# A change to a kernel

A Trainium2 kernel in Tile. Each change is traced through the code before it is run; then its result is given, and at the end why.

## The inputs

From the reference program:

~~~python
D_MODEL = 2048
BATCH = 1
SEQ = 512
DEPTH = 1
D_MIX = D_MODEL
ROPE_THETA = 10000.0
RMS_EPS = 1e-6
NEG_INF = -1e30
TINY = 1e-30
Q_BLOCK = 128
WIDTH_A = D_MIX // 2
HEAD_DIM_A = 128
N_HEADS_A = WIDTH_A // HEAD_DIM_A
N_KV_A = 2
GROUP_A = N_HEADS_A // N_KV_A
KV_A = N_KV_A * HEAD_DIM_A
CMP_BLOCK = 32
CMP_STRIDE = 16
CMP_HIDDEN = 256
SEL_BLOCK = 64
SEL_TOPK = 16
SEL_Q_CHUNK = 32
WIN_A = 512
FORCE_SCORE = 1e4
WIDTH_B = D_MIX - WIDTH_A
HEAD_DIM_B = 64
N_HEADS_B = WIDTH_B // HEAD_DIM_B
N_KV_B = 2
GROUP_B = N_HEADS_B // N_KV_B
KV_B = N_KV_B * HEAD_DIM_B
WIN_B = 128
IN_SIZES = (WIDTH_A, KV_A, KV_A, KV_A, KV_A, KV_A, KV_A, WIDTH_A, 3 * N_HEADS_A,
            WIDTH_B, KV_B, KV_B, WIDTH_B)
D_IN = 2 * WIDTH_A + 6 * KV_A + 3 * N_HEADS_A + 2 * WIDTH_B + 2 * KV_B
kernel_name = 'nsa_swa_sink_hybrid_block'
_drawn_inputs = setup_inputs
def setup_inputs(seed: int = 0) -> dict:
    key = jax.random.key(seed)
    ks = jax.random.split(key, 12)
    def nrm(k, shape, scale):
        return jax.random.normal(k, shape, jnp.float32) * scale
    flat_in = CMP_BLOCK * HEAD_DIM_A
    return {
        'x': nrm(ks[0], (BATCH, SEQ, D_MODEL), 1.0),
        'w_in': nrm(ks[1], (DEPTH, D_MODEL, D_IN), D_MODEL ** -0.5),
        'cmp_k_w1': nrm(ks[2], (DEPTH, flat_in, CMP_HIDDEN), flat_in ** -0.5),
        'cmp_k_w2': nrm(ks[3], (DEPTH, CMP_HIDDEN, HEAD_DIM_A), CMP_HIDDEN ** -0.5),
        'cmp_v_w1': nrm(ks[4], (DEPTH, flat_in, CMP_HIDDEN), flat_in ** -0.5),
        'cmp_v_w2': nrm(ks[5], (DEPTH, CMP_HIDDEN, HEAD_DIM_A), CMP_HIDDEN ** -0.5),
        'cmp_k_pos': nrm(ks[6], (DEPTH, CMP_BLOCK, HEAD_DIM_A), 0.1),
        'cmp_v_pos': nrm(ks[7], (DEPTH, CMP_BLOCK, HEAD_DIM_A), 0.1),
        'sinks': nrm(ks[8], (DEPTH, N_HEADS_B), 1.0),
        'w_out': nrm(ks[9], (DEPTH, D_MIX, D_MODEL), D_MIX ** -0.5),
        'norm_g': 1.0 + nrm(ks[10], (DEPTH, D_MODEL), 0.01),
        'final_g': 1.0 + nrm(ks[11], (D_MODEL,), 0.01),
    }
def setup_inputs(seed=0):
    import zlib
    import numpy as np
    out = dict(_drawn_inputs(seed))
    spreads = {}
    factors = {'cmp_k_w1': 2.782,
     'cmp_k_w2': 2.803,
     'cmp_k_pos': 8.0,
     'cmp_v_pos': 12.824,
     'sinks': 36.586,
     'norm_g': 8.0,
     'final_g': 33.758}
    for name, (base, spread) in spreads.items():
        noise = np.random.default_rng([zlib.crc32(name.encode()), seed]).standard_normal(out[name].shape)
        drawn = base * np.exp(spread * noise) if base else spread * noise
        out[name] = __import__('jax').numpy.asarray(drawn.astype(out[name].dtype))
    for name, factor in factors.items():
        out[name] = (out[name] * factor).astype(out[name].dtype)
    return out
~~~

## The kernel

This version passes the check below. Parts that the changes do not touch are left out, as marked.

~~~python
from contextlib import ExitStack, contextmanager, nullcontext
import numpy as np
import concourse.bass as bass
import concourse.tile as tile
from concourse import mybir
from concourse.masks import make_identity
from concourse._compat import with_exitstack
F32 = mybir.dt.float32
F32R = mybir.dt.float32r
AF = mybir.ActivationFunctionType
ALU = mybir.AluOpType
AX = mybir.AxisListType
PSUM = bass.MemoryType.PSUM
P = 128
S = 512
D = 2048
KT = D // P
NQ = S // P
EPS = 1e-6
TINY = 1e-30
NEG = -1e30
# ... lines 22 to 33 stand in the diff
        return tc.tile_pool(name=name, bufs=bufs, side=side)
    const = ctx.enter_context(sb("const"))
    wp = ctx.enter_context(sb("wp", bufs=3))
    ident = const.tile([P, P], F32, name="ident")
    make_identity(nc, ident)
    tab = const.tile([P, TAB_W], F32, name="tab")
    dmask = tab[:, 0:512]
    cmask = tab[:, 512:512 + NQ * CMP]
    bmask = tab[:, 512 + NQ * CMP:768 + NQ * CMP]
    small = const.tile([P, 8], F32, name="small")
    rstd, eps = small[:, 0:NQ], small[:, NQ:NQ + 1]
    rstdb = const.tile([P, S], F32, name="rstdb")
    gates = const.tile([P, NQ, 24], F32, name="gates")
    gt = const.tile([P, KT + 1], F32, name="gt")
    rowvalid = gt[:, KT:KT + 1]
    def dram(name, *shape):
        return tc.dram_tile(list(shape), F32, name=name)
    Kd = dram("Kd", 2, P, CMP + 1024)
    Vd = dram("Vd", 2, P, NQ - 1, 2, P)
    wd = dram("wd", 2, P, KT // 2, 256)
    yd = [dram(f"yd{h}", P, S) for h in range(16)]
    yw = [dram(f"yw{h}", 2, P, S) for h in range(6)]
    dve.memset(eps, EPS)
    act.activation(rstd[:, 0:1], eps, AF.Copy)
    last = {}
    raws = [0]
    def weights(tag):
        return (wk if tag == "raw3" else wp).tile([P, 1024], F32, name="raw", tag=tag, bufs=1)
# ... lines 62 to 69 stand in the diff
        return rw
    def load_unit(src, width, opening=False, place=EVEN, after=None, after_lo=None, loaded=None):
        rw = loaded or raw()
        hi, lo = words(place)
        if loaded is None:
            last["dma"] = (nc.scalar if opening else nc.sync).dma_start(rw[:, :width], src).ins
        if opening:
            dve.tensor_copy(hi[:, :width], rw[:, :width])
        else:
            with tc.issue_after(after) if after else nullcontext():
                last["hi"] = act.activation(hi[:, :width], rw[:, :width], AF.Copy).ins
        with tc.issue_after(after_lo) if after_lo else nullcontext():
            last["lo"] = dve.tensor_tensor(out=lo[:, :width], in0=rw[:, :width], in1=hi[:, :width].bitcast(F32),
                                           op=ALU.subtract).ins
        return hi, lo
    edge = ctx.enter_context(sb("edge", side="right"))
    edge.tile([P, 8], F32, name="edge")
    yp = ctx.enter_context(sb("yp", side="right"))
    xstack = ctx.enter_context(ExitStack())
    xpool = ctx.enter_context(sb("xpool", side="right"))
    xh = xpool.tile([P, KT, S], F32R, name="xh")
    xl = xpool.tile([P, KT, S], F32R, name="xl")
# ... lines 92 to 96 left out
    recent = {}
    def mm3(ps, ah, al, bh, bl, first, last, go_on=False):
        pe.matmul(ps, ah, bh, start=first, stop=False, skip_group_check=go_on)
        pe.matmul(ps, ah, bl, start=False, stop=False, skip_group_check=go_on)
        recent["mm"] = pe.matmul(ps, al, bh, start=False, stop=last, skip_group_check=go_on).ins
    flat = xh.rearrange("p k s -> p (k s)")
    def step(bank, still, moving):
        with tc.issue_after(recent["mm"]):
            recent["mm"] = pe.matmul(bank[:, 0:256], still, moving, start=True, stop=True).ins
# ... lines 106 to 108 left out
        last["rope"] = dve.tensor_tensor(out=t2[64:128], in0=ps[0:64], in1=sin[0:64], op=ALU.mult).ins
# ... lines 110 to 113 left out
    psp = ctx.enter_context(tc.tile_pool(name="psp", bufs=2, space=PSUM, side="right"))
# ... lines 115 to 117 left out
    def load_x(k):
        xr = tmp("xr")
# ... lines 120 to 135 left out
    def bank(i):
        if i >= 6:
            return psp.tile([P, 512], F32, name="pj", tag="pj")
        return ps0.tile([P, 512], F32, name=f"bank{i}", tag=f"bank{i}")
# ... lines 140 to 142 left out
    still = s0.tile([P, P], mybir.dt.bfloat16, name="still")
# ... lines 144 to 148 left out
    for k in range(KT):
        if k == 0:
            hi, lo = load_unit(w0[:, 0, 0:512], 512, opening=True)
            xr = load_x(k)
        else:
            xr = load_x(k)
# ... lines 155 to 164 left out
    act.activation(rstdb, psr, AF.Sqrt, bias=eps, scale=1.0 / D)
# ... lines 166 to 176 left out
    even = [x.rearrange("p (m e) s -> p e m s", e=2)[:, 0, :, 0:256].bitcast(F32) for x in (xh, xl)]
    pu = [yp.tile([P, 4, 256], F32R, name=f"pu{j}", tag=f"yp{j}") for j in range(8)]
    qw = [qf.tile([P, 8, 256], F32R, name=f"qw{e}") for e in range(2)]
    xf = {}
# ... lines 181 to 185 left out
        for nm, k, hs in (("12", 2 * m + 1, H0), ("21", 2 * m, H1), ("22", 2 * m + 1, H1), ("w", 2 * m, H0)):
            xf[nm, m] = (xh[:, k, hs], xl[:, k, hs])
    def proj(src, parity=None, jobs=None, place=None):
        ps = place() if place else psp.tile([P, S], F32, name="pj", tag="pj")
        ready = []
        ks = list(range(KT))
        if parity is not None:
            ks = list(range(parity, KT, 2)) + list(range(1 - parity, KT, 2))
# ... lines 194 to 207 left out
        act.activation(st, zr, AF.Tanh, scale=0.5)
        dve.scalar_tensor_tensor(out=st, in0=st, scalar=1.0, in1=zr, op0=ALU.add, op1=ALU.mult)
        return st
    def q_rope(ps, cos, sin, t1=None):
        if t1 is None:
            t1 = wk.tile([P, S], F32, name="t1", tag="t1", bufs=1)
        t2 = wk.tile([P, S], F32, name="t2", tag="t2", bufs=1)
# ... lines 215 to 219 left out
    def q_split(t1, engine=pool):
        qh = wk.tile([P, S], F32R, name="qh", tag="qh", bufs=1)
        ql = wk.tile([P, S], F32R, name="ql", tag="ql", bufs=1)
        last["qh"] = act.activation(qh, t1, AF.Copy).ins
        engine.tensor_tensor(out=ql, in0=t1, in1=qh.bitcast(F32), op=ALU.subtract)
        return qh, ql
    def y_pair(j):
        pair = yp.tile([P, 2, S], F32, name=f"yp{j}", tag=f"yp{j}")
        yt[2 * j], yt[2 * j + 1] = pair[:, 0, :], pair[:, 1, :]
    def finish(h, op, st):
        dst = yt[h] if yt[h] is not None else st
        dve.scalar_tensor_tensor(out=dst, in0=op, scalar=0.5, in1=st, op0=ALU.mult, op1=ALU.mult)
        if yt[h] is None:
            (pool if h < 6 else nc.sync).dma_start(yd[h], st)
    psB = ExitStack()
    pst = psB.enter_context(tc.tile_pool(name="pstB", bufs=2, space=PSUM, side="left"))
    psob = psB.enter_context(tc.tile_pool(name="psob", bufs=1, space=PSUM, side="left"))
    psb = ExitStack()
    pssb = psb.enter_context(tc.tile_pool(name="pssB", bufs=2, space=PSUM, side="right"))
    wks = ctx.enter_context(ExitStack())
    wk = wks.enter_context(sb("wk", bufs=2))
    wk.tile([P, 32], F32, name="space", tag="space", bufs=1)
    wbs = ExitStack()
# ... lines 243 to 253 stand in the diff
    KBH = wb.tile([P, 2, S], F32R, name="KBH")
    KBL = wb.tile([P, 2, S], F32R, name="KBL")
    VB = wb.tile([P, NQ, 2, P], F32R, name="VB")
    def build_k(t1, g):
        kd = wb.tile([P, S], F32, name="kd", tag="kd")
        for half in range(2):
            for v in range(2):
                d = half * 64 + v * 32
                r = half * 64 + g * 32
                act.activation(kd[d:d + 32], t1[r:r + 32], AF.Copy)
        act.activation(KBH[:, g, :], kd, AF.Copy)
        pool.tensor_tensor(out=KBL[:, g, :], in0=kd, in1=KBH[:, g, :].bitcast(F32), op=ALU.subtract)
    def build_v():
        vv = vbf.rearrange("p t (g d) -> p t g d", g=2)
        act.activation(VB[:, :, :, 0:64], vv, AF.Copy)
        pool.tensor_tensor(out=VB[:, :, :, 64:128], in0=vv, in1=VB[:, :, :, 0:64].bitcast(F32), op=ALU.subtract)
    def qb_evac(ps, i):
        t1 = q_rope(ps, cosB, sinB)
# ... lines 272 to 286 left out
    def softmax_b(i, q2):
# ... lines 288 to 291 left out
        for part in range(2):
            sums = wk.tile([P, 3, 2, 2], F32, name="sums", tag="sums")
            mn, dn, ex = sums[:, 0], sums[:, 1], sums[:, 2]
            for e in range(2):
# ... lines 296 to 305 left out
                for v in range(2):
                    dve.tensor_tensor_reduce(out=tt[:, v, 0:n], in0=sp[:, v, 0:n], in1=bmask[:, 256 - n:256],
                                             scale=-SCALE_B, scalar=1e38, op0=ALU.add, op1=ALU.min,
# ... lines 309 to 325 left out
    def attn_b(i, tts, st):
        g = i // 4
        op = psob.tile([P, NQ, 2, P], F32, name="opb", tag="opb")
        for kt in (0, 2, 3, 1):
            tp = pst.tile([P, S], F32, name="tp", tag="tp")
# ... lines 331 to 337 left out
            ph, pl = [p.rearrange("p (q v c) -> p q v c", v=2, c=P) for p in split_pt(tp[:, 0:n])]
            for a in ((0, 1) if kt == 1 else (0,)):
                at = slice(a, a + (1 if kt == 1 else nsl))
                ot = slice(kt + at.start, kt + at.stop)
                pe.matmul(op[:, ot], VB[:, kt, g, :], ph[:, at], start=kt in (0, 2), stop=False)
                pe.matmul(op[:, ot], VB[:, kt, g, :], pl[:, at], start=False, stop=kt == 1)
        ob = wb.tile([P, S], F32, name="ob", tag="ob")
        oc = ob.rearrange("p (q c) -> p q c", c=P)
        for v in range(2):
            hs = slice(v * 64, v * 64 + 64)
            act.activation(oc[hs], op[64:128, :, v, :], AF.Copy)
            dve.tensor_tensor(out=oc[hs], in0=op[0:64, :, v, :], in1=oc[hs], op=ALU.add)
        finish(i, ob, st)
        if i < 6:
            store_words(i, st, ob.bitcast(F32R))
    def store_words(h, y, hi):
        act.activation(hi, y, AF.Copy)
        pool.dma_start(yw[h][0], hi.bitcast(F32))
        less = wk.tile([P, S], F32R, name="less", tag="xr", bufs=1)
        act.activation(less, hi.bitcast(F32), AF.Copy, scale=-1.0)
# ... lines 358 to 373 stand in the diff
        with tc.issue_after(last["lo"]), tc.issue_after(last["hi"]):
            act.activation(xr[:, 1, :], xr[:, 1, :], AF.Copy, scale=go)
            dve.tensor_tensor(out=a21, in0=a11, in1=a21, op=ALU.subtract)
            dve.scalar_tensor_tensor(out=a11, in0=a11, scalar=ge, in1=a12, op0=ALU.mult, op1=ALU.subtract)
            dve.scalar_tensor_tensor(out=a12, in0=a21, scalar=ge, in1=a12, op0=ALU.mult, op1=ALU.subtract)
            dve.tensor_tensor(out=a22, in0=a22, in1=a12, op=ALU.add)
            for (hi, lo), src, scale in zip(words, (a11, a12, a21, a22), (1.0, -1.0, ge, 1.0)):
                act.activation(hi, src, AF.Copy, scale=scale)
                dve.scalar_tensor_tensor(out=lo, in0=src, scalar=scale, in1=hi.bitcast(F32), op0=ALU.mult,
# ... lines 383 to 398 stand in the diff
    q2 = qb_evac(acc0[2], 0)
    build_k(kb1, 0)
    vt = wk.tile([P, S], F32, name="vt", tag="t1", bufs=1)
    dve.tensor_tensor(out=vt, in0=acc0[1], in1=rstdb, op=ALU.mult)
    tp = pst.tile([P, S], F32, name="tp", tag="tp")
    for t in range(NQ):
        pe.transpose(tp[:, t * P:t * P + P], vt[:, t * P:t * P + P], ident)
    act.activation(vbf.rearrange("p a b -> p (a b)"), tp, AF.Copy)
    build_v()
    sts = [z_evac(acc0[3])]
    qn = qb_evac(q1, 1)
    sts.append(z_evac(z1))
    xr = None
    for i in range(8):
# ... lines 413 to 416 left out
        if 0 < i < 7:
            xr = rows(i - 1)
            sts.append(z_evac(proj(wz[8 + i + 1])))
        if i + 2 < 8:
            spare = (lambda: psob.tile([P, 2, S], F32, name="opb", tag="opb")[:, 0]) if i == 0 else None
            qn = qb_evac(proj(wz[i + 2], place=spare), i + 2)
        if i == 6:
            nc.sync.dma_start(cosA, rope[:, 0, :])
            nc.sync.dma_start(sinA, rope[:, 1, :])
# ... lines 426 to 432 stand in the diff
            attn_b(i, tts, sts[i])
        else:
            with tc.issue_after(recent["mm"]):
                attn_b(i, tts, sts[i])
    wbs.close()
    psB.close()
    psb.close()
    kvstack = xstack.enter_context(ExitStack())
    kv = kvstack.enter_context(sb("kvA", side="right"))
    VH, VL = [kv.tile([P, NQ - 1, 2, P], F32R, name=f"V{e}") for e in "HL"]
    VF = kv.tile([P, 2, 2, 256], F32, name="VF")
    VC = [kv.tile([P, P], F32R, name=f"VC{g}") for g in range(2)]
    ahead = ExitStack()
    quarters = [ahead.enter_context(sb(f"ahead{e}", side="right")).tile([P, 1024], F32, name=f"ahead{e}") for e in range(2)]
# ... lines 447 to 468 stand in the diff
        return ps1[i // 4].tile([P, S], F32, name=f"bank{i}", tag=f"bank{i}")
    cw2s = pp.tile([P, 2, 2, P], F32, name="cw2s")
    E2 = pp.tile([P, 64], F32, name="E2")
    pos = pp.tile([P, 2, 32], F32, name="pos")
    nc.sync.dma_start(cw2s, cw2)
    nc.sync.dma_start(E2, e2)
    nc.sync.dma_start(pos, cpos)
# ... lines 476 to 484 stand in the diff
        return split_hi
    def unit(raw):
        hi, lo = words(STILL)
        split(hi, lo, raw)
        return hi, lo
    def prod(bank, u, op, new):
        for m in range(8):
            cs = slice(m * P, m * P + P)
            ah, al = xf[op, m]
            mm3(bank, u[0][:, cs], u[1][:, cs], ah, al, new and m == 0, m == 7, not new)
    tags = ["raw3", "raw0", "raw1", "raw2"]
    turns = []
    added = []
    def load_quarter(src, tag, quarter):
        t = weights(tag)
        last["dma"] = last["quarter"] = nc.sync.dma_start(t, src[quarter]).ins
        return t
    def run(hooks, name):
        for job in hooks.get(name, ()):
            job()
    def seven(i, early=(), done=None, hooks=None, extra=None, final=False, apart=False):
        src = wq[i]
        early = list(early)
# ... lines 508 to 519 left out
            qv = wk.tile([P, S], F32, name="t1", tag="t1", bufs=1)
# ... lines 521 to 547 left out
        if not final:
            u2 = unit(x3)
            prod(pb[:, H0], u2, "21", False)
            half = act.activation(zr[:, H1], pb[:, H0], AF.Copy).ins
# ... lines 552 to 588 left out
    def turn(v, out=None, engine=None):
        t2 = wk.tile([P, S], F32, name="t2", tag="t2", bufs=1)
        for a, b in ((0, 64), (64, 0)):
            dve.tensor_tensor(out=t2[a:a + 64], in0=v[b:b + 64], in1=sinA[b:b + 64], op=ALU.mult)
        dve.tensor_tensor(out=v, in0=v, in1=cosA, op=ALU.mult)
        if out is None:
            last["turn"] = (engine or dve).tensor_tensor(out=v, in0=v, in1=t2, op=ALU.add).ins
        else:
            dve.tensor_tensor(out=out, in0=by_block(v), in1=by_block(t2), op=ALU.add)
    def by_block(v):
        return v.rearrange("p (b j) -> p j b", j=16)
    def pair(h, hooks=None, extra=None):
        def q_done(qv):
            turn(qv, engine=pool if h < 6 else dve)
            return q_split(qv, pool if h < 6 else dve)
        qq, zr = seven(2 + h, done=q_done, hooks=hooks, extra=extra, final=h == 7)
        last["jj"] = dve.tensor_tensor(out=zr, in0=zr, in1=rstdb, op=ALU.mult).ins
        def silu():
            st = wk.tile([P, S], F32, name="st", tag="st")
            act.activation(st, zr, AF.Tanh, scale=0.5)
# ... lines 609 to 637 stand in the diff
        return a1
    def compress_hidden(a1, hp):
        for i in range(2):
            pe.matmul(hp[:, i * 64:i * 64 + 64], a1[:, i * P:(i + 1) * P], E2, start=True, stop=True)
        th = pp.tile([P, P], F32, name="th0", tag="th0")
        act.activation(th, hp[:, 0:P], AF.Tanh, scale=0.5)
        sl = pp.tile([P, 2, 64], F32, name="sl", tag="sl")
        dve.scalar_tensor_tensor(out=sl.rearrange("p a b -> p (a b)"), in0=th, scalar=1.0, in1=hp[:, 0:P],
                                 op0=ALU.add, op1=ALU.mult)
        return sl
    def compressed_keys(acc):
        sl = compress_hidden(acc, bank(5))
        kcp = bank(5)
        for i in range(2):
            pe.matmul(kcp[:, 0:64], cw2s[:, 0, i, :], sl[:, i, :], start=i == 0, stop=i == 1)
        kct = pp.tile([P, 64], F32, name="kct")
        act.activation(kct, kcp[:, 0:64], AF.Copy, scale=0.5)
        k0, k1 = [pp.tile([P, 2, CMP], F32R, name=f"k{g}w") for g in range(2)]
        for g, (h, l) in enumerate(((k0[:, 0], k0[:, 1]), (k1[:, 0], k1[:, 1]))):
            src = kct[:, g * 32:g * 32 + 32]
            act.activation(h, src, AF.Copy)
            dve.tensor_tensor(out=l, in0=src, in1=h.bitcast(F32), op=ALU.subtract)
        for e in range(2):
            pool.dma_start(Kd[e, :, 0:CMP], k1[:, e].bitcast(F32))
        return k0
# ... lines 663 to 677 left out
    def key_words(v, g, w):
        if not g:
            views = [k[:, CMP:].rearrange("p (t w c) -> p w t c", w=2, c=P)[:, w] for k in (KH, KL)]
        else:
            tiles = [wk.tile([P, S], F32R, name="k1", tag="ph"), wk.tile([P, S], F32R, name="k1", tag="pl")]
# ... lines 683 to 690 left out
    def fifth(n):
        return pp.tile([P, 1056], F32, name="raw5", tag=f"kvt{n}")[:, 0:1024]
    def sums(t, src, first, other):
        last["dma"] = nc.sync.dma_start(t, src[first]).ins
        pool.dma_start(t, src[other], accum_op=ALU.add)
    def fifth_sum(g):
        if ready:
            return ready.pop()
        t = fifth(1)
        sums(t, wq[1 - g], 0, 2)
        return t
    def keys(g, hooks, early=()):
        def one(v):
            turn(v)
            key_words(v, g, 0)
        zr = seven(1 - g, early, done=one, hooks=hooks, extra=lambda: fifth_sum(g), apart=g == 0)[1]
        def other():
            turn(zr)
# ... lines 709 to 791 stand in the diff
    KH, KL = [kv.tile([P, CMP + 1056], F32R, name=f"K{e}")[:, 0:CMP + 1024] for e in "HL"]
    for e, k in enumerate((KH, KL)):
        act.activation(k[:, 0:CMP], k0w[:, e].bitcast(F32), AF.Copy)
    sum_of_head = fifth(0)
    def load_sum():
        with tc.issue_after(last["quarter"]):
            sums(sum_of_head, wq[2], 0, 2)
    other = keys(0, {"22": [other, load_sum]})
    head0 = pair(0, {"22": [other]}, lambda: sum_of_head)
    pps.close()
    ps1s.close()
    psl = ctx.enter_context(ExitStack())
    pst = psl.enter_context(tc.tile_pool(name="pst", bufs=2, space=PSUM, side="left"))
# ... lines 805 to 809 left out
    def attn_a(h, qh, ql, st):
# ... lines 811 to 814 left out
        for pair in range(2):
            tt = wa.tile([P, 1792 if pair else 768], F32, name=f"tt{pair}", tag=f"tt{pair}")
            sums = wk.tile([P, 2, 2, 3], F32, name="sums", tag="sums")
            mn, dn = sums[:, 0], sums[:, 1]
            views = []
            off = 0
            for i in range(2):
# ... lines 822 to 834 left out
                dve.tensor_tensor_reduce(out=tc_[:, qt, :], in0=sp[:, 224:256], in1=cmask[:, qt * CMP:(qt + 1) * CMP],
                                         scale=-SCALE_A, scalar=1e38, op0=ALU.add, op1=ALU.min, accum_out=mn[:, i, 0:1])
                for w in range(2):
                    tv = tt[:, off:off + n]
                    last["score", qt] = dve.tensor_tensor_reduce(
                        out=tv.rearrange("p (t c) -> p t c", c=P), in0=blk[:, w],
                        in1=dmask[:, 512 - n:512].rearrange("p (t c) -> p t c", c=P),
                        scale=-SCALE_A, scalar=1e38, op0=ALU.add, op1=ALU.min, accum_out=mn[:, i, 1 + w:2 + w]).ins
# ... lines 843 to 852 left out
            last["gate", pair] = dve.tensor_tensor(
                out=dn, in0=dn, in1=gates[:, 2 * pair:2 * pair + 2, 3 * h:3 * h + 3], op=ALU.mult).ins
# ... lines 855 to 862 left out
            blocks = [(w, kt) for kt in range(nfull) for w in range(2)]
            first = pair == 0
            for bi in range(0, len(blocks), 2):
                tp = pst.tile([P, S], F32, name="tp", tag="tp")
# ... lines 867 to 871 left out
                ph, pl = split_pt(tp)
# ... lines 873 to 879 left out
            tp = pst.tile([P, S], F32, name="tp", tag="tp")
# ... lines 881 to 885 left out
            pd = wk.tile([P, 256], F32, name="pd", tag="pd", bufs=1)
            pcr = wk.tile([P, 256], F32R, name="pcr", tag="pcr", bufs=1)
# ... lines 888 to 928 left out
    psf1 = ctx.enter_context(tc.tile_pool(name="psf1", bufs=2, space=PSUM, side="right"))
    wks.close()
    cmb = ctx.enter_context(sb("cmb", side="right"))
    so = ctx.enter_context(sb("so"))
# ... lines 933 to 944 left out
        last["lo"] = dve.tensor_tensor(out=lo, in0=src, in1=hi.bitcast(F32), op=ALU.subtract).ins
# ... lines 946 to 959 left out
        for nm, src in (("p", a11), ("u", a12), ("q", a21)):
# ... lines 961 to 997 left out
        act.activation(v, v, AF.Copy, scale=rs2[:, t, 1:2])
# ... lines 999 to 1021 left out
        two = [from_pool.tile([P, S], F32, name=tag, tag=tag) for e in range(2)]
        return [two[t // 2][:, t % 2 * 256:t % 2 * 256 + 256] for t in range(NQ)]
    acc = [quarter_banks(psp, "pj"), quarter_banks(psf1, "oa")]
    for c, u, ms in ((0, 0, ()), (0, 1, ()), (0, 2, ()), (1, 0, (0, 1, 2)), (1, 1, (3, 4)), (1, 2, (5, 6)), (0, 3, ()),
                     (1, 3, (7,))):
        hi, lo = load_unit(wo0[:, c, u], 1024, place=MOVING, loaded=first_units.pop(0) if first_units else None, after=last["qh"],
                           after_lo=low_y[11] if (c, u) == (0, 2) else last["turn"])
# ... lines 1029 to 1069 left out
    def halves(raw, to=None):
        hi, lo = to or words(MOVING)
# ... lines 1072 to 1076 left out
    for n in range(1, 4):
        xs.append([late(2 * n - 2 + T) for T in range(2)])
        src = wos[n - 1]
        ba, bb, bx, bc = [as_pair(b) for b in (banks1 if n == 1 else banks(n))]
# ... lines 1081 to 1098 left out
            return wr.tile([P, 1024], F32, name="rw", tag="rw", bufs=2)
# ... lines 1100 to 1112 left out
        def product(bank, units, op, new, ts=(0, 1)):
            for m in range(8):
                hi, lo = units[m // 4]
                cs = slice((m % 4) * 256, (m % 4) * 256 + 256)
                ah, al = ops[op, m]
# ... lines 1118 to 1139 left out
        else:
            ch = [load(chain(), 0, g) for g in range(2)]
            for g in range(2):
                other = load(raw(), 2, g)
# ... lines 1144 to 1183 left out
        else:
# ... lines 1185 to 1191 left out
            def pair():
# ... lines 1193 to 1205 left out
            def mm(*a):
# ... lines 1207 to 1288 left out
def _tables():
    def rope(d):
# ... lines 1291 to 1300 left out
    caus = np.where(j <= p, 0.0, NEG)
    band = np.where(j > p, 0.0, NEG)
    c = np.arange(CMP)[None, :]
    cm = [np.where((16 * c + 31 <= q * P + p) & (c < 31), 0.0, NEG) for q in range(NQ)]
    tabs = np.concatenate([np.zeros((P, 384)), caus] + cm + [band, caus], axis=1).astype(np.float32)
    return np.ascontiguousarray(ro), np.ascontiguousarray(tabs)
def kernel(**inputs):
# ... lines 1308 to 1310 left out
    from concourse.bass_utils import run_bass_kernel_spmd as _run
    a = {k: np.asarray(v) for k, v in inputs.items()}
    x = a["x"][0]
    w = a["w_in"][0].reshape(KT, P, -1).transpose(1, 0, 2)
    wo = a["w_out"][0].reshape(2, 8, P, 4, 512)[::-1].reshape(KT, P, 4, 512)
    def cols(o, n):
        return w[:, :, o:o + n]
    perm = np.concatenate([np.arange(h * 64 + e * 32, h * 64 + e * 32 + 32) for e in range(2) for h in range(2)])
    qb = [cols(3608 + i * P, P)[:, :, perm] for i in range(8)]
# ... lines 1320 to 1336 stand in the diff
        "wo0": wo[ORDER][:, :, 0].reshape(4, 4, P, 2, 256).transpose(2, 3, 0, 1, 4).reshape(P, 2, 4, 1024),
        "wos": wo[:, :, 1:].reshape(2, 4, 2, P, 3, 2, 256).transpose(4, 2, 5, 0, 3, 1, 6).reshape(3, 4, 2, P, 1024),
        "cw1": np.stack([a["cmp_k_w1"][0], a["cmp_v_w1"][0]]).reshape(2, 32, P, 256).transpose(2, 0, 1, 3)
        .reshape(P, 2, 8, 1024),
        "cw2": np.stack([a["cmp_k_w2"][0], a["cmp_v_w2"][0]]).reshape(2, 2, P, P).transpose(2, 0, 1, 3),
        "cpos": np.stack([a["cmp_k_pos"][0], a["cmp_v_pos"][0]]).transpose(2, 0, 1),
        "e2": e2,
        "rope": ro,
        "tabs": tabs,
        "sinks": np.broadcast_to(a["sinks"][0][None, :], (P, 16)),
        "gT": np.concatenate([a["norm_g"][0].reshape(KT, P).T, (np.arange(P)[:, None] >= 31).astype(np.float32)], axis=1),
        "fg": np.broadcast_to(a["final_g"][None, :], (P, D)),
    }
    arrays = {k: np.ascontiguousarray(v) for k, v in arrays.items()}
    nc = _bacc.Bacc("TRN2", target_bir_lowering=False, num_devices=1, dynamic_dma_scratch_size=1024)
    args = [nc.dram_tensor(k, v.shape, _mybir.dt.from_np(v.dtype), kind="ExternalInput").ap() for k, v in arrays.items()]
    out = nc.dram_tensor("out_0", (P, NQ, D), F32, kind="ExternalOutput").ap()
    with _tile.TileContext(nc, schedule_with_timeline_sim=True) as tc:
        hybrid_block(tc, *args, out)
# ... lines 1356 to 1358 left out
~~~

## The check

Each version is built for the chip and then run in the instruction-level simulator with its race detector on. The run must end, and the outputs must be finite and agree with the reference within bounds. A version can fail by a data race, a semaphore race, a deadlock, NaN or inf, wrong values, a read of memory that it has not written, or a refusal by the build. The simulator fills memory that was never written with NaN and refuses most reads of bytes that still belong to an earlier tile. Tile gives a tile its slot at its first write; tiles of one tag take their slots in the order in which the code first writes them, while other ready work may be reordered; a deadlock over slots is found when the kernel is built.

## Change 1, to the kernel above

~~~diff
--- before.py
+++ after.py
@@ -22,12 +22,12 @@
 SCALE_A = 128 ** -0.5
 SCALE_B = 64 ** -0.5
 CMP = 32
-MOVING, EVEN, STILL, BELOW = 0, 16, 32, 48
+MOVING, EVEN, STILL = 0, 16, 32
 WARM = 40
 ORDER = [0, 1, 2, 3, 4, 5, 8, 9, 10, 11, 6, 7, 12, 13, 14, 15]
 TAB_W = 512 + NQ * CMP + 256
 @with_exitstack
-def hybrid_block(ctx, tc, xT, xtm, w0, wv0, wv1, wz, wq, wo0, wos, cw1, cw2, cpos, e2, rope, tabs, sinks, gT, fg, out):
+def hybrid_block(ctx, tc, xT, xtm, w0, wv, wg, wz, wq, wo0, wos, cw1, cw2, cpos, e2, rope, tabs, sinks, gT, fg, out):
     nc = tc.nc
     pe, act, dve, pool = nc.tensor, nc.scalar, nc.vector, nc.gpsimd
     def sb(name, bufs=1, side=None):
@@ -62,8 +62,8 @@
     def raw():
         raws[0] += 1
         return weights(f"raw{raws[0] % 3}")
-    def words(place):
-        return [wp.tile([P, 1088], F32R, name=nm, tag=nm)[:, place:place + 1024] for nm in ("whi", "wlo")]
+    def words(place, width=1024):
+        return [wp.tile([P, 1088], F32R, name=nm, tag=nm)[:, place:place + width] for nm in ("whi", "wlo")]
     def load_raw(src, width=1024):
         rw = raw()
         last["dma"] = nc.sync.dma_start(rw[:, :width], src).ins
@@ -243,11 +243,11 @@
     wb = wbs.enter_context(sb("wb"))
     rb = wbs.enter_context(sb("rb"))
     def split_pt(tp):
-        ph, pl = [wk.tile([P, S], F32R, name=nm, tag=nm)[:, 0:tp.shape[-1]] for nm in ("ph", "pl")]
+        ph, pl = [wk.tile([P, 576], F32R, name=nm, tag=nm)[:, 0:tp.shape[-1]] for nm in ("ph", "pl")]
         act.activation(ph, tp, AF.Copy)
         dve.tensor_tensor(out=pl, in0=tp, in1=ph.bitcast(F32), op=ALU.subtract)
         return ph, pl
-    vbf = wb.tile([P, NQ, P], F32, name="vbf")
+    vbf = wb.tile([P, NQ, P], F32, name="vbf", tag="ob")
     sk = wb.tile([P, 5, 16], F32, name="sk")
     nc.sync.dma_start(sk[:, 0, :], sinks)
     act.activation(sk[:, 1, :], sk[:, 0, :], AF.Copy, scale=-1.0)
@@ -358,16 +358,12 @@
         pool.dma_start(yw[h][1], y)
         pool.dma_start(yw[h][1], less.bitcast(F32), accum_op=ALU.add)
     def rows(m):
-        if m < 6:
-            xr = rb.tile([P, 2, S], F32, name="rows", tag="rows")
-        else:
-            xr = wk.tile([P, 2, S], F32, name="rows", tag="raw3", bufs=1)
+        xr = rb.tile([P, 2, S], F32, name="rows", tag="rows")
         with tc.issue_after(last["dma"]):
             nc.sync.dma_start(xr, xT[:, 2 * m:2 * m + 2, :])
         return xr
     def build(m, xr):
-        two = wb.tile([P, 2, 256], F32, name="wf", tag="kd") if m < 6 else \
-            wk.tile([P, 2, 256], F32, name="wf", tag="t1", bufs=1)
+        two = wb.tile([P, 2, 256], F32, name="wf", tag="kd")
         words = [xf[nm, m] for nm in "puq"] + [[two[:, e].bitcast(F32R) for e in range(2)]]
         ge, go = [gt[:, 2 * m + e:2 * m + e + 1] for e in range(2)]
         a11, a21, a12, a22 = xr[:, 0, H0], xr[:, 0, H1], xr[:, 1, H0], xr[:, 1, H1]
@@ -383,16 +379,6 @@
                                          op1=ALU.subtract)
         with tc.issue_after(last["dma"]):
             nc.sync.dma_start(wd.rearrange("e p m c -> p e m c")[:, :, m], two)
-    def tok_chunk(wsrc, ks, width, accs, u, shared, pair):
-        hi, lo = pair
-        pitch = 1024 // ks if ks > 2 else 320
-        for j in range(ks):
-            k = ks * u + j
-            for t in range(NQ):
-                ts = slice(t * P, (t + 1) * P)
-                mm3(accs[t][:, 0:width], xh[:, k, ts], xl[:, k, ts], hi[:, j * pitch:j * pitch + width],
-                    lo[:, j * pitch:j * pitch + width], k == 0 and not (shared and t % 2),
-                    k == KT - 1 and (t % 2 == 1 or not shared))
     q1, z1 = proj(wz[1]), proj(wz[9])
     kb1 = wk.tile([P, S], F32, name="kb1", tag="xr", bufs=1)
     q_rope(acc0[0], cosB, sinB, kb1)
@@ -426,7 +412,10 @@
             dve.tensor_tensor(out=cosA, in0=cosA, in1=rstdb, op=ALU.mult)
             dve.tensor_tensor(out=sinA, in0=sinA, in1=rstdb, op=ALU.mult)
         if i == 7:
+            xr = rows(6)
             kc = [proj(wz[16]), proj(wz[17])]
+            build(6, xr)
+            build(7, rows(7))
         elif i:
             build(i - 1, xr)
         if i < 7:
@@ -447,22 +436,20 @@
     KH = KL = None
     pps = ExitStack()
     pp = pps.enter_context(sb("pp"))
-    def v_evac(w, accs):
-        other = [wk.tile([P, NQ, P], F32R, name="v1", tag=tag, bufs=1 + (w == 0)) for tag in (("ph", "pl"), ("xr", "t2"))[w]]
-        vts = []
-        for t in range(NQ):
-            vt = VF[:, t // 2, w, :] if t % 2 else wk.tile([P, 256], F32, name="vt", tag=(("qh", "ql"), ("t1", "pcr"))[w][t // 2], bufs=1)
-            act.activation(vt, accs[t][:, 0:256], AF.Copy, scale=rstd[:, t:t + 1])
-            vts.append(vt)
-        def tile_words(t):
-            for g, (h, l) in enumerate(((VH[:, t, w], VL[:, t, w]), (other[0][:, t], other[1][:, t]))):
-                vg = vts[t][:, g * P:g * P + P]
-                act.activation(h, vg, AF.Copy)
-                pool.tensor_tensor(out=l, in0=vg, in1=h.bitcast(F32), op=ALU.subtract)
-            if t == NQ - 2:
-                for e in range(2):
-                    pool.dma_start(Vd[e, :, :, w], other[e][:, 0:NQ - 1].bitcast(F32))
-        return [lambda t=t: tile_words(t) for t in range(NQ - 1)]
+    def v_words(w, t, src):
+        if t % 2:
+            vt = VF[:, t // 2, w, :]
+        else:
+            vt = wk.tile([P, 256], F32, name="vt", tag="xr", bufs=1)
+        act.activation(vt, src, AF.Copy, scale=rstd[:, t:t + 1])
+        if t == NQ - 1:
+            return
+        other = wk.tile([P, 2, P], F32R, name="v1", tag="pcr", bufs=1)
+        for g, (h, l) in enumerate(((VH[:, t, w], VL[:, t, w]), (other[:, 0], other[:, 1]))):
+            vg = vt[:, g * P:g * P + P]
+            act.activation(h, vg, AF.Copy)
+            pool.tensor_tensor(out=l, in0=vg, in1=h.bitcast(F32), op=ALU.subtract)
+        pool.dma_start(Vd[:, :, t, w].rearrange("e p c -> p e c"), other.bitcast(F32))
     ps1s = ExitStack()
     ps1 = [ps1s.enter_context(tc.tile_pool(name=f"ps1{side[0]}", bufs=1, space=PSUM, side=side)) for side in ("left", "right")]
     def bank(i):
@@ -476,9 +463,21 @@
     posw = pp.tile([P, 2, 32, 2], F32R, name="posw")
     act.activation(posw[:, :, :, 0], pos, AF.Copy)
     dve.tensor_tensor(out=posw[:, :, :, 1], in0=pos, in1=posw[:, :, :, 0].bitcast(F32), op=ALU.subtract)
-    kvts = [pp.tile([P, 2, 16, 33], F32, name=f"kvt{b}", tag=f"kvt{b}") for b in range(2)]
-    for b in range(2):
-        dve.memset(kvts[b][:, :, :, 32:33], 0.0)
+    blocks = [[pp.tile([P, 8, 144], F32R, name="kvw", tag=f"kvt{n}") for n in range(2)],
+              [wk.tile([P, 4, 144], F32R, name="kvw", tag=tag) for tag in ("ph", "ph", "pl", "pl")]]
+    def block_words(b, g, src):
+        per = 16 // len(blocks[b])
+        for n, tile_ in enumerate(blocks[b]):
+            hi, lo = [tile_[:, :, 4:132].rearrange("p j (c q) -> p j c q", q=4)[:, :, :, 2 * e + g] for e in range(2)]
+            split(hi, lo, src[:, n * per:(n + 1) * per, :])
+    def positions(b, col, tiles=None):
+        per = 16 // len(blocks[b])
+        for n, tile_ in enumerate(blocks[b]):
+            if tiles is None or n in tiles:
+                j = 16 * col + n * per
+                for e in range(2):
+                    src = posw[:, b, j:j + per, e].unsqueeze(2).to_broadcast([P, per, 2])
+                    dve.tensor_copy(tile_[:, :, 4 * col + 2 * e:4 * col + 2 * e + 2], src)
     def split(hi, lo, src):
         split_hi = act.activation(hi, src, AF.Copy).ins
         last["lo"] = dve.tensor_tensor(out=lo, in0=src, in1=hi.bitcast(F32), op=ALU.subtract).ins
@@ -609,29 +608,24 @@
             dve.scalar_tensor_tensor(out=st, in0=st, scalar=1.0, in1=zr, op0=ALU.add, op1=ALU.mult)
             return st
         return qq, silu if h == 7 else silu()
-    def compress_unit(b, u, acc, pair=None):
-        F = wk.tile([P, 4, P], F32R, name="F", tag=("ph", "pl")[u % 2])
-        hi, lo = [F[:, :, e * 64:e * 64 + 64].rearrange("p j (g b) -> p j g b", g=2) for e in range(2)]
+    def compress_unit(b, u, acc):
         off, j0 = u // 4, 4 * u % 16
-        for g in range(2):
-            src = kvts[b][:, g, j0:j0 + 4, off:off + 31]
-            act.activation(hi[:, :, g, 0:31], src, AF.Copy)
-            dve.tensor_tensor(out=lo[:, :, g, 0:31], in0=src, in1=hi[:, :, g, 0:31].bitcast(F32), op=ALU.subtract)
-        for e, word in enumerate((hi, lo)):
-            src = posw[:, b, 4 * u:4 * u + 4, e].unsqueeze(2).to_broadcast([P, 4, 2])
-            dve.tensor_copy(word[:, :, :, 31], src)
-        wh, wl = pair
+        per = 16 // len(blocks[b])
+        if off and j0 % per == 0:
+            positions(b, 1, [j0 // per])
+        wh, wl = words(MOVING, 1088)
         for half in range(2):
             n = half if u % 2 else 2
             r = wk.tile([P, S], F32, name="cw", tag="st") if n == 2 else \
                 wk.tile([P, S], F32, name="cw", tag=("qh", "ql")[n], bufs=1)
             last["dma"] = nc.sync.dma_start(r, cw1[:, b, u, half * S:half * S + S]).ins
-            cs = slice(half * S, half * S + S)
-            split(wh[:, cs], wl[:, cs], r)
+            split(*[w[:, half * 544:half * 544 + 544].rearrange("p (j c) -> p j c", c=272)[:, :, 0:256] for w in (wh, wl)],
+                  r.rearrange("p (j c) -> p j c", c=256))
         for j in range(4):
-            cs = slice(j * 256, j * 256 + 256)
-            pe.matmul(acc[:, 0:256], F[:, j], wh[:, cs], start=u == 0 and j == 0, stop=False)
-            pe.matmul(acc[:, 0:256], F[:, j], wl[:, cs], start=False, stop=u == 7 and j == 3)
+            still = blocks[b][j0 // per][:, j0 % per + j, 4 * off:4 * off + P]
+            cs = slice(j * 272, j * 272 + 256)
+            pe.matmul(acc[:, 0:256], still, wh[:, cs], start=u == 0 and j == 0, stop=False)
+            recent["mm"] = pe.matmul(acc[:, 0:256], still, wl[:, cs], start=False, stop=u == 7 and j == 3).ins
     def compress_sum(acc):
         a1 = wk.tile([P, 256], F32, name="a1", tag="pd", bufs=1)
         act.activation(a1, acc[:, 0:256], AF.Copy)
@@ -709,83 +703,136 @@
             key_words(zr, g, 1)
         return other
     def values(v, g):
-        dve.tensor_tensor(out=kvts[1][:, g, :, 0:32], in0=by_block(v), in1=by_block(rstdb), op=ALU.mult)
-    def units(b, us):
-        return [lambda u=u: compress_unit(b, u, cacc[b]) for u in us]
-    def turned(ps, out, tags):
+        src = wk.tile([P, 16, 32], F32, name="kvt", tag=("t2", "xr")[g], bufs=1)
+        dve.tensor_tensor(out=src, in0=by_block(v), in1=by_block(rstdb), op=ALU.mult)
+        block_words(1, g, src)
+    def turned(g, ps, tags):
         t1, t2 = rope_mul(*[wk.tile([P, S], F32, name="t", tag=tag, bufs=1) for tag in tags], ps, cosA, sinA)
-        dve.tensor_tensor(out=out, in0=by_block(t1), in1=by_block(t2), op=ALU.add)
-    banks6 = [bank(e) for e in range(6)]
-    vacc = [banks6[0:4], [banks6[4 + t // 2][:, t % 2 * 256:t % 2 * 256 + 256] for t in range(NQ)]]
-    first_words = load_unit(wv1[:, 0], 1024, place=MOVING)
+        src = wk.tile([P, 16, 32], F32, name="kvt", tag=("xr", "t1")[g], bufs=1)
+        dve.tensor_tensor(out=src, in0=by_block(t1), in1=by_block(t2), op=ALU.add)
+        block_words(0, g, src)
+    early, ready = quarters[:1], quarters[1:]
+    raw_of = {}
+    def load_half(name, quarter, g, t):
+        raw_of[name, g] = t
+        last["dma"] = nc.sync.dma_start(t, wv[quarter, g]).ins
+    load_half("22", 3, 0, weights("raw1"))
+    gw = [wk.tile([P, 8, 24], F32, name="gw", tag=tag, bufs=1) for tag in ("pcr", "pd")]
+    for e in range(2):
+        nc.sync.dma_start(gw[e], wg[:, e])
+    for b in range(2):
+        positions(b, 0)
     for g in range(2):
-        turned(kc[g], kvts[0][:, g, :, 0:32], (("t1", "t2"), ("qh", "ql"))[g])
+        turned(g, kc[g], (("t1", "t2"), ("qh", "ql"))[g])
     for g in range(2):
+        raws[0] = 49
         values(proj(wz[18 + g]), g)
+        if g == 0:
+            load_half("22", 3, 1, weights("raw3"))
     cacc = [psp.tile([P, S], F32, name="pj", tag="pj"), None]
-    xr = rows(6)
-    early, ready = quarters[:1], quarters[1:]
-    places = [words(MOVING), words(BELOW), words(BELOW)]
-    def by_halves(src):
-        rw = raw()
-        last["dma"] = nc.sync.dma_start(rw, src).ins
-        for cs in (slice(0, 512), slice(512, 1024)):
-            split(places[0][0][:, cs], places[0][1][:, cs], rw[:, cs])
-        return places[0]
-    step(vacc[1][0], xh[:, 0, 0:P], flat[:, 32:288])
-    for u in range(4):
-        tok_chunk(wv1, 4, 256, vacc[1], u, True, by_halves(wv1[:, u]) if u else first_words)
-        if u == 3:
-            first_raw = load_raw(wv0[:, 0], 560)
-        for n in (2 * u, 2 * u + 1):
-            compress_unit(0, n, cacc[0], places[1 + n % 2])
-        with tc.issue_after(last["dma"]):
-            if u == 1:
-                last["dma"] = nc.sync.dma_start(*early, wq[0][3]).ins
-            if u == 2:
-                sums(*ready, wq[0], 0, 2)
-        if u == 0:
-            build(6, xr)
-            xr = rows(7)
-        if u == 2:
-            build(7, xr)
-    for u in range(8):
-        rw = load_raw(wv0[:, u], 560) if u else first_raw
-        vw = words(MOVING)
-        last["hi"] = split(*[w[:, 0:640].rearrange("p (j c) -> p j c", c=320)[:, :, 0:280] for w in vw],
-              rw[:, 0:560].rearrange("p (j c) -> p j c", c=280))
-        tok_chunk(wv0, 2, 280, vacc[0], u, False, vw)
-        if u == 0:
-            with tc.issue_after(last["hi"]):
-                v_jobs = v_evac(1, vacc[1])
-            csum = compress_sum(cacc[0])
-            cacc[1] = bank(4)
-        compress_unit(1, u, cacc[1], words(BELOW))
-        if 1 <= u <= 3:
-            v_jobs[u - 1]()
-        if u == 1:
-            k0w = compressed_keys(csum)
-        if u == 3:
-            with tc.issue_after(last["dma"]):
-                early.append(load_quarter(wq[0], tags[0], 0))
+    for ms in (slice(0, 4), slice(4, 8)):
+        for e in range(2):
+            pool.dma_start(even[e][:, ms], wd[e, :, ms])
+    pair22, pair11 = [bank(4), bank(5)], [bank(0), bank(1)]
+    bx, bc = bank(2), bank(3)
+    vd, vj = [wk.tile([P, 2, 256], F32, name=nm, tag=tag, bufs=1) for nm, tag in (("vd", "t1"), ("vj", "t2"))]
+    def wide(name, banks, new, gate, jobs):
+        for m in range(8):
+            if m % 2 == 0:
+                src = raw_of[name, m // 4][:, m % 4 * 256:m % 4 * 256 + 512].rearrange("p (j c) -> p j c", c=256)
+                pair = [w[:, 0:640].rearrange("p (j c) -> p j c", c=320) for w in words(MOVING)]
+                split(*[w[:, :, 0:256] for w in pair], src)
+                gh, gl = [w[:, :, 256:280] for w in pair]
+                act.activation(gh, gate[:, m:m + 2, :], AF.Copy)
+                pool.tensor_tensor(out=gl, in0=gate[:, m:m + 2, :], in1=gh.bitcast(F32), op=ALU.subtract)
+            ah, al = xf[name, m]
+            for t in range(2):
+                ts = slice(t * P, t * P + P)
+                mm3(banks[t][:, 0:280], ah[:, ts], al[:, ts], pair[0][:, m % 2, 0:280], pair[1][:, m % 2, 0:280],
+                    new and m == 0, m == 7, not new)
+            if m % 4 == 3:
+                run(jobs, m // 4)
+    def narrow(name, out, new, jobs):
+        for m in range(8):
+            if m % 4 == 0:
+                pair = words(MOVING)
+                split(*pair, raw_of[name, m // 4])
+            ah, al = xf[name, m]
+            cs = slice(m % 4 * 256, m % 4 * 256 + 256)
+            for t in range(2):
+                ts = slice(t * P, t * P + P)
+                mm3(out[:, t * 256:t * 256 + 256], ah[:, ts], al[:, ts], pair[0][:, cs], pair[1][:, cs],
+                    new and m == 0 and t == 0, m == 7 and t == 1, not new)
+            if m % 4 == 3:
+                run(jobs, m // 4)
+    def units(*us):
+        return [lambda u=u: compress_unit(u // 8, u % 8, cacc[u // 8]) for u in us]
+    def add(out, a, b, op=ALU.add):
+        dve.tensor_tensor(out=out, in0=a, in1=b, op=op)
+    for g in range(2):
+        load_half("p", 0, g, weights(("raw2", "raw0")[g]))
+    for g in range(2):
+        load_half("21", 1, g, quarters[g])
+    wide("22", pair22, True, gw[1], {0: units(0), 1: units(1)})
+    for t in range(2):
+        act.activation(vd[:, t], pair22[t][:, 0:256], AF.Copy, scale=-1.0)
+    pool.tensor_tensor(out=gw[1], in0=gw[1], in1=gw[0], op=ALU.add)
+    wide("p", pair11, True, gw[0], {0: units(2), 1: units(3)})
+    for t in range(2):
+        add(vd[:, t], vd[:, t], pair11[t][:, 0:256])
+    wide("21", pair22, False, gw[0], {0: units(4), 1: units(5)})
+    for t in range(2):
+        add(vj[:, t], vd[:, t], pair22[t][:, 0:256])
+    for t in range(2):
+        dve.tensor_scalar(gates[:, 2 + t, :], pair22[t][:, 256:280], rstd[:, 2 + t:3 + t], None, op0=ALU.mult)
+        v_words(1, 2 + t, pair22[t][:, 0:256])
+    for g in range(2):
+        load_half("w", 2, g, quarters[g])
+        raw_of["12", g] = raw_of["p", g]
+        add(raw_of["12", g], raw_of["12", g], raw_of["w", g])
+        add(raw_of["w", g], raw_of["w", g], raw_of["22", g])
+    wide("12", pair11, False, gw[1], {0: units(6), 1: units(7)})
+    for t in range(2):
+        add(vj[:, t], vj[:, t], pair11[t][:, 0:256], ALU.subtract)
+    for t in range(2):
+        dve.tensor_scalar(gates[:, t, :], pair11[t][:, 256:280], rstd[:, t:t + 1], None, op0=ALU.mult)
+        v_words(0, t, pair11[t][:, 0:256])
+    csum = compress_sum(cacc[0])
+    cacc[1] = bank(4)
+    for g in range(2):
+        raw_of["u", g] = raw_of["p", g]
+        add(raw_of["u", g], raw_of["u", g], raw_of["22", g])
+    narrow("u", bx, True, {0: units(8, 9), 1: units(10)})
+    k0w = compressed_keys(csum)
+    early.append(load_quarter(wq[0], tags[0], 0))
+    early.append(load_quarter(wq[0], tags[2], 2))
+    added.append(early[2])
+    pool.dma_start(early[2], wq[0][3], accum_op=ALU.add)
+    for g in range(2):
+        raw_of["q", g] = raw_of["p", g]
+        pool.dma_start(raw_of["q", g], wv[1, g], accum_op=ALU.add)
+    add(vd, vd, bx.rearrange("p (t c) -> p t c", c=256))
+    narrow("w", bc, True, {0: units(11, 12), 1: units(13)})
+    add(vd, vd, bc.rearrange("p (t c) -> p t c", c=256))
+    last["dma"] = nc.sync.dma_start(early[0], wq[0][3]).ins
+    sums(*ready, wq[0], 0, 2)
+    for t in range(2):
+        v_words(0, 2 + t, vd[:, t])
+    narrow("q", bx, False, {0: units(14), 1: units(15)})
+    early.append(load_quarter(wq[0], tags[3], 1))
+    add(vj, vj, bx.rearrange("p (t c) -> p t c", c=256))
+    def last_words():
+        for t in range(2):
+            v_words(1, t, vj[:, t])
     def gate_evac():
-        for t in range(NQ):
-            dve.tensor_scalar(gates[:, t, :], vacc[0][t][:, 256:280], rstd[:, t:t + 1], None, op0=ALU.mult)
         act.activation(gates, gates, AF.Tanh, scale=0.5)
         dve.tensor_scalar(gates, gates, 0.5, 0.5, op0=ALU.mult, op1=ALU.add)
         gc = gates[:, 0, :].rearrange("p (h b) -> p h b", b=3)[:, :, 0]
         dve.tensor_scalar(gc, gc, rowvalid, None, op0=ALU.mult)
-    early += [load_quarter(wq[0], c, quarter) for c, quarter in zip(tags[2:], (2, 1))]
-    with tc.issue_after(last["lo"]):
-        for ms in (slice(0, 4), slice(4, 8)):
-            for e in range(2):
-                pool.dma_start(even[e][:, ms], wd[e, :, ms])
-            if not added:
-                added.append(early[2])
-                pool.dma_start(early[2], wq[0][3], accum_op=ALU.add)
+    raws[0] = 64
     csum = compress_sum(cacc[1])
     hidden = []
-    other = keys(1, {"22": [gate_evac, lambda: [job() for job in v_evac(0, vacc[0])]], "p": [lambda: hidden.append(compress_hidden(csum, bank(5)))],
+    other = keys(1, {"22": [last_words, gate_evac], "p": [lambda: hidden.append(compress_hidden(csum, bank(5)))],
                      "12": [lambda: compressed_values(*hidden)]}, early)
     ahead.close()
     kv = kvstack.enter_context(sb("kvK", side="right"))
@@ -1320,17 +1367,19 @@
     zb = [cols(4888 + i * P, P) for i in range(8)]
     first = np.concatenate([cols(4632, P)[:, :, perm], cols(4760, P), qb[0], zb[0]], axis=2)
     pairs = [(1664, 2176), (1536, 2048)] + [(h * P, 2560 + h * P) for h in range(8)]
-    e2 = np.tile(np.eye(64, dtype=np.float32), (2, 1))
-    for r in range(0, P, 32):
-        g = r // 32 % 2
-        e2[r + 31, g * 32:g * 32 + 32] = 1.0
+    e2 = np.zeros((P, 64), np.float32)
+    for r in range(4):
+        g = r % 2
+        e2[r, g * 32:g * 32 + 32] = 1.0
+        e2[np.arange(r + 4, P, 4), np.arange(g * 32, g * 32 + 31)] = 1.0
     ro, tabs = _tables()
     arrays = {
         "xT": x.reshape(S, KT, P).transpose(2, 1, 0),
         "xtm": x.reshape(NQ, P, D).transpose(1, 0, 2),
         "w0": first.reshape(P, 8, 1024),
-        "wv0": np.concatenate([cols(1792, 256), cols(3584, 24)], axis=2).reshape(P, 8, 560),
-        "wv1": cols(2304, 256).reshape(P, 4, 1024),
+        "wv": np.stack([cols(o, 256)[:, e::2] for e in range(2) for o in (1792, 2304)]).reshape(4, P, 2, 1024)
+        .transpose(0, 2, 1, 3),
+        "wg": np.stack([cols(3584, 24)[:, e::2] for e in range(2)], axis=1),
         "wz": np.stack(qb + zb + [cols(1024 + i * P, P) for i in range(4)]).reshape(20, P, 2, 1024),
         "wq": np.stack([np.stack([cols(o, P)[:, e::2] for e in range(2) for o in pair]) for pair in pairs])
         .reshape(10, 4, P, 1024),
~~~

### Trace

1. Hunks in order.
   - The `BELOW` constant goes; the arguments become `wv, wg`; `words` gains a width.
   - `split_pt` tiles grow to 576 columns. `vbf` moves to tag `ob`.
   - `rows`/`build` use only `rb` and `wb`. `tok_chunk` goes. Builds 6 and 7 move into `i == 7`.
   - `v_evac` becomes `v_words` (tags `xr`, `pcr`).
   - `kvts` become `blocks` on `kvt0/1` and `ph, ph, pl, pl`, with `block_words` and `positions`.
   - `compress_unit` takes its stationary operand straight from `blocks`.
   - The V and gate projection becomes a seven-product scheme on banks 0 to 5. `e2`, `wv` and `wg` are new host layouts.

2. Builds. Trips i=1..6 do rows(0..5) and build(0..5). Trip 7 does rows(6), build 6, rows(7), build 7, all before `wbs.close()`. `rows` has one slot, free once build 6 has read it; `kd` likewise waits for the `wd` DMA. All eight m of `wd` are written before the `even` DMAs read it.

3. Is x still needed when `pool.dma_start(even[e][:, ms], wd...)` overwrites even k, columns 0:256? The last full-x readers are `proj(wz[16..19])`, all traced earlier. Afterwards "12" reads odd/H0, "21" even/H1 and "22" odd/H1. Of the products, only "w" reads the overwritten part, and it wants the new words. Closed.

4. `vbf` on `ob`: [P,4,128] is 2048 B, as `ob` is. `build_v` is its last printed reader, before attn_b(0) writes `ob`.

5. Block layout. A row has 144 columns: data at 4+4c+2e+g, c=0..31, covers 4..131; `positions(b,0)` writes 0..3.
   - off=0 reads 0:128, off=1 reads 4:132. All of these are written; 132:144 is never read.
   - For off=1, columns 4..7 (c=0) are overwritten by positions 16+. b=0, per=8: at u=4 (j0=0) tile 0, at u=6 (j0=8) tile 1. b=1, per=4: at each of u=4..7. The off=0 readers of each tile came earlier, so it is a write-after-read that Tile tracks.
   - Output row r<4 is position with g=r%2, spread over 32 columns by `e2`. Rows 4+4c+r go to column g*32+c: `np.arange(r+4,P,4)` has 31 entries for r=0 (4..124) and for r=3 (7..127). The shapes match.

6. Slots of blocks[1]: wk has bufs=2, so two `ph` and two `pl` are live together, the last until unit 15. Does anything take `ph` or `pl` meanwhile? `compress_unit` uses `st`, `qh`, `ql`; `v_words` uses `xr`, `pcr`; `compress_sum` uses `pd`. `key_words` takes them only for g=1, after unit 15. No cycle. The per-tile size is 4*144=576, the width that `split_pt` now has too.

7. One-buffer tags. `turned(0)`: t1, t2, src xr. `turned(1)`: qh, ql, src t1. `values`: t2, then xr. Then vd on t1 and vj on t2. `gw` sits on pcr and pd (768 B each): gw[0] is last read by wide "21", before `v_words(1,2)` takes pcr; gw[1] by wide "12", before `compress_sum` takes pd. vd is last read before `keys(1)`. vj is read in hook "22", as `last_words`; whether `seven` claims t2 or xr before that hook stands in lines left out. The printed `turn`, which takes t2, is called from `done`, and `zr[:, H1]` is filled after product "21". Nothing printed shows a conflict.

8. Raw tiles. "22" is in raw1 and raw3. `raws[0] = 49` makes each `proj` use 50%3=2 and 51%3=0, so those two are spared. "p" takes raw2 and raw0; "21" and then "w" take `quarters`. wq loads go into raw3 and raw1 only after the "u" additions read "22", into quarters[0] after narrow "w", and into raw2 after narrow "q". The early list is quarters 3, 0, 2(+3), 1, the old order.

9. Algebra. Quarters are B11, B12, B21, B22. From `build`: p=A11−A12, q=A11−A21, u=A12−q, w=A22+q−A12.
   - pair22 = A22B22, vd = −A22B22. pair11 = pB11, vd += it. "21" makes pair22 = A21B12+A22B22 = C22; vj = pB11+A21B12.
   - "12" uses B11+B21: pair11 becomes A11B11+A12B21 = C11; vj −= C11.
   - "u" uses U=B11+B21+B22, since p was summed in place. vd+uU+w(B21+B22) = A21B11+A22B21 = C21.
   - bx += q(U+B12) gives A12U+qB12; vj+bx = A11B12+A12B22 = C12.
   - Gates: pGe+A12(Go+Ge) and A22Go+A21Ge are right; `gw[1]` is summed after "22" and before "12". All correct.

10. PSUM. In `narrow`, two halves share bank bx; start is set only at m=0, t=0. The Trainium skill's PSUM page says that `first_mm` clears the bits of the whole bank, and a later matmul without it overwrites where the bit is clear, so t=1 columns 256:512 overwrite first and then add. "q" continues with no start in between; reads do not change bits. Does the group check object to t=1 with no start? The removed `tok_chunk` used the same shared form (`shared and t % 2`, no skip flag), in the kernel above, which passes the check. The resumed groups pass `not new` as the skip flag. Banks: two `pj` plus six is 8. cacc[1]=bank(4) and the key banks(5) wait for pair22's last readers, traced earlier.

11. Operands. `pool.tensor_tensor` for gl and gw has SBUF only. `add` with `pair22[t]` or bx has one PSUM input. Moving width 280 is below 512. `words(MOVING,1088)` splits as 4*272; `half*544` and `j*272` agree. `raw_of[...][:, m%4*256: +512]` ends at 1024 for m=2 and m=6.

12. Host: `wv` ends [4,2,P,1024] and wv[q,g] is [P,1024]; wg[:,e] is [P,8,24]. Dict order matches the signature. `Vd[:, :, t, w]` rearranged is [P,2,P], equal to `other`.

13. DMA accumulation: the Trainium skill's DMA page demands the earlier DMA's semaphore before an accumulate on the same bytes, and issue from GpSimd. `raw_of["q"]` and `early[2]` accumulate on pool in tracked tiles, so Tile puts in the waits after the DVE sum, the matmul splits and the load.

14. Space: wk grows 4*256=1024 B and kvt 2*384=768 B, while `vbf` gives back 2048 B in phase B. The phase-A total cannot be formed from the printed lines.

15. Weighing: no fault found. The riskiest access is `last_words` reading vj in the hook; hook "22" preceding the printed `turn` closes it as far as shown. Space and unseen tags in `seven` remain as risk. The version is expected to pass.

Verdict before the run: it passes the check (chance of passing: 77 in 100).

### Result

The version passed the check. It also gave the right result on a Trainium2 chip.

## Why change 1 passed

A near version was refused by the build:

~~~text
AssertionError: matmul: the stationary operand (lhsT) lowers to [[1152, 128], [33, 4], [1, 32]], which must be a [K, M] pattern with exactly one free dimension (got 3 dims including the partition dim); slice or rearrange lhsT so its free dims merge (the compiler back end: "RHS AP can only have one free dimension")
  line 757, in wide: run(jobs, m // 4)
  line 505, in run: job()
  line 772, in <lambda>: return [lambda u=u: compress_unit(u // 8, u % 8, cacc[u // 8]) for u in us]
  line 629, in compress_unit: pe.matmul(acc[:, 0:256], still, wh[:, cs], start=u == 0 and j == 0, stop=False)
~~~

From that version to this one (the hunks that bear on the fault; 3 others are left out):

~~~diff
--- before.py
+++ after.py
@@ -466,9 +466,8 @@
     blocks = [[pp.tile([P, 8, 144], F32R, name="kvw", tag=f"kvt{n}") for n in range(2)],
               [wk.tile([P, 4, 144], F32R, name="kvw", tag=tag) for tag in ("ph", "ph", "pl", "pl")]]
-    gsum = pp.tile([P, 8, 24], F32, name="gsum")
     def block_words(b, g, src):
         per = 16 // len(blocks[b])
         for n, tile_ in enumerate(blocks[b]):
-            hi, lo = [tile_[:, :, (2 * e + g) * 33 + 1:(2 * e + g) * 33 + 33] for e in range(2)]
+            hi, lo = [tile_[:, :, 4:132].rearrange("p j (c q) -> p j c q", q=4)[:, :, :, 2 * e + g] for e in range(2)]
             split(hi, lo, src[:, n * per:(n + 1) * per, :])
     def positions(b, col, tiles=None):
@@ -477,8 +476,7 @@
             if tiles is None or n in tiles:
                 j = 16 * col + n * per
-                words = tile_[:, :, 0:132].rearrange("p j (e g c) -> p j e g c", e=2, g=2)
                 for e in range(2):
                     src = posw[:, b, j:j + per, e].unsqueeze(2).to_broadcast([P, per, 2])
-                    dve.tensor_copy(words[:, :, e, :, col], src)
+                    dve.tensor_copy(tile_[:, :, 4 * col + 2 * e:4 * col + 2 * e + 2], src)
     def split(hi, lo, src):
         split_hi = act.activation(hi, src, AF.Copy).ins
@@ -625,5 +623,5 @@
                   r.rearrange("p (j c) -> p j c", c=256))
         for j in range(4):
-            still = blocks[b][j0 // per][:, j0 % per + j, 0:132].rearrange("p (a c) -> p a c", c=33)[:, :, off:off + 32]
+            still = blocks[b][j0 // per][:, j0 % per + j, 4 * off:4 * off + P]
             cs = slice(j * 272, j * 272 + 256)
             pe.matmul(acc[:, 0:256], still, wh[:, cs], start=u == 0 and j == 0, stop=False)
@@ -1371,8 +1369,8 @@
     pairs = [(1664, 2176), (1536, 2048)] + [(h * P, 2560 + h * P) for h in range(8)]
     e2 = np.zeros((P, 64), np.float32)
-    for r in range(0, P, 32):
-        g = r // 32 % 2
+    for r in range(4):
+        g = r % 2
         e2[r, g * 32:g * 32 + 32] = 1.0
-        e2[np.arange(r + 1, r + 32), np.arange(g * 32, g * 32 + 31)] = 1.0
+        e2[np.arange(r + 4, P, 4), np.arange(g * 32, g * 32 + 31)] = 1.0
     ro, tabs = _tables()
     arrays = {
~~~

The riskiest new access is the stationary operand. `compress_unit` no longer copies each slice into a packed `F` tile; it feeds `pe.matmul` straight from the stored blocks.

The near version kept four runs of 33 columns per row and sliced `[:, :, off:off + 32]`. Four runs of 32 at step 33 cannot merge. The build refused this as `[[1152, 128], [33, 4], [1, 32]]`, where 1152 is 8*144, the partition row. The rule comes from the message: lhsT must have exactly one free dimension.

This version interleaves the four word-and-head streams. Data goes to column 4+4c+2e+g and positions to `4 * col + 2 * e`. The line `[:, j0 % per + j, 4 * off:4 * off + P]` is then one run of 128 columns: 0:128 for off=0, 4:132 for off=1.

The shift by one block is a shift by four columns. `positions(b, 1, ...)` overwrites columns 4 to 7, block 0's data, which off=1 no longer needs.

The output rows are reordered too, and `e2` follows. Rows 0 to 3 carry the position terms, and `np.arange(r + 4, P, 4)` gives 31 rows for 31 columns. An old `e2` with this layout would likely give wrong values (not run).

The trace in hindsight. The forecast was right. Step 5 decided it: it derived the reads 0:128 and 4:132 and matched them to `e2`. Recounted, its columns, position writes and 31 entries hold. It did not name the rule that the near version broke, one free dimension for lhsT; step 11 checked moving widths and engine memories but not the stationary pattern, though step 5's ranges satisfy it. The seven-product algebra in step 9 also recomputes correctly for all four quarters and the gates. The result settles the space total that step 14 could not form, the group check asked about in step 10, and the use of t2 and xr inside `seven`, which step 7 left open on lines left out.

To carry over. When a matmul's lhsT is changed from a packed copy to a view of a larger tile, write out its lowered pattern for every offset and check that the free part merges into one dimension. If the columns are interleaved to get there, recheck the matrix that consumes the permuted output rows.
